# Transformer block with two attention branches, cross-attention and grouped mixture-of-experts

A Trainium2 kernel in Tile, and a series of changes to it. Each change is traced through the code, then its result is given.

The kernel runs one transformer block over 256 tokens, with 4 KiB activation tiles in the 21 `a4` slots of `big` and 16 KiB weight tiles in `wpool`. Dense products split each operand into a high and a low part and accumulate three matmuls per pair in PSUM, with the weight halves passing through `whl`, three slots each for the high and the low parts. `Pump` interleaves Python generators that evacuate PSUM, apply rotary terms and run attention, so that their instructions are traced between the matmuls of `slab`. The router then places tokens into 32 slots per expert; groups of four experts are gathered, multiplied and scattered back, and a `tc.If` branch handles experts with more than 32 tokens. Tile derives the semaphores and gives out slots, and a tile's slot returns only after its last accessor.

## The inputs

The reference program's inputs, by name, type and shape:

~~~text
x: float32 [1, 256, 2048]
mem: float32 [1, 256, 2048]
positions: int32 [1, 256]
g_mix: float32 [1, 2048]
w_in: float32 [1, 2048, 9752]
cmp_pe_k: float32 [1, 32, 128]
cmp_w1_k: float32 [1, 4096, 128]
cmp_w2_k: float32 [1, 128, 128]
cmp_pe_v: float32 [1, 32, 128]
cmp_w1_v: float32 [1, 4096, 128]
cmp_w2_v: float32 [1, 128, 128]
w_br_nsa: float32 [1, 1024, 2048]
w_br_sb: float32 [1, 1024, 2048]
w_o: float32 [1, 2048, 2048]
g_cross: float32 [1, 2048]
g_mem: float32 [1, 2048]
w_cq: float32 [1, 2048, 512]
w_ck: float32 [1, 2048, 512]
w_cv: float32 [1, 2048, 512]
w_co: float32 [1, 512, 2048]
g_moe: float32 [1, 2048]
w_rg: float32 [1, 2048, 4]
b_rg: float32 [1, 4]
w_re: float32 [1, 2048, 32]
b_re: float32 [1, 32]
w_eg: float32 [1, 4, 8, 2048, 512]
w_eu: float32 [1, 4, 8, 2048, 512]
w_ed: float32 [1, 4, 8, 512, 2048]
g_final: float32 [2048]
~~~

## The kernel

This version passes the check below. Parts that the changes do not touch are left out, as marked.

~~~python
import math
from collections import deque
from contextlib import ExitStack
from functools import partial
import ml_dtypes
import numpy as np
import concourse.bass as bass
import concourse.tile as tile
from concourse import mybir
from concourse._compat import with_exitstack
F32 = mybir.dt.float32
F32R = mybir.dt.float32r
BF = mybir.dt.bfloat16
I32 = mybir.dt.int32
AF = mybir.ActivationFunctionType
OP = mybir.AluOpType
AX = mybir.AxisListType
P = 128
D = 2048
T = 256
NEG = -1e30
EPS = 1e-6
SCALE = 128.0 ** -0.5
NE = 32
SL = 32
NG = NE // 4
TWO_PI_PARTS = 6
MANUAL = False
WARM = 9
WARM0 = 9
def _pi_parts():
    r, parts = 2.0 * math.pi, []
    for _ in range(TWO_PI_PARTS - 1):
        e = math.floor(math.log2(r)) - 5
        c = math.floor(r / 2.0 ** e) * 2.0 ** e
        parts.append(c)
        r -= c
    parts.append(r)
    return parts
_CST = {}
def _constants():
    p = np.arange(P)[:, None]
    c = np.arange(P)[None, :]
    parts = [
        ("ident", (p == c).astype(np.float32)),
        ("lneg", np.where(p >= c, -1.0, 0.0)),
# ... lines 47 to 61 left out
def _constants_bf():
    p = np.arange(P)[:, None]
    c = np.arange(P)[None, :]
    blk = np.arange(16)[None, :]
    parts = [p == c, np.where(c > p, NEG, 0.0), np.where(p >= c, NEG, 0.0), p < c, np.ones((P, P))]
    e, f = np.arange(8)[:, None], np.arange(8)[None, :]
    ahead = np.concatenate([f < e, f > e], 1).reshape(1, P)
    parts.append(np.broadcast_to(ahead, (P, P)))
    parts += [np.where((blk < 15) & (16 * blk + 31 <= p + i * P), 0.0, NEG) for i in range(2)]
    return np.ascontiguousarray(np.concatenate(parts, 1).astype(ml_dtypes.bfloat16))
_CST_ARRAY = _constants()
_CSTB_ARRAY = _constants_bf()
class Pump:
    def __init__(self, banks):
        self.queue, self.active, self.done = deque(), [], set()
        self.banks, self.width = banks, 2
    def add(self, gen, name=None):
        self.queue.append((gen, name))
    def now(self, gen, name=None):
        self.active.insert(0, (gen, name, True))
    def step(self):
        while self.queue and sum(not x[2] for x in self.active) < self.width:
            self.active.append((*self.queue.popleft(), False))
        for it in list(self.active):
            try:
                next(it[0])
            except StopIteration:
                self.active.remove(it)
                self.done.add(it[1])
    def until(self, *names):
        for _ in range(4000):
            if all(n in self.done for n in names):
                return
            self.step()
        raise RuntimeError(f"never done: {names}")
    def wait(self, *names):
        while not all(n in self.done for n in names):
            yield
    def take(self, n=1):
        while self.banks < n:
            yield
        self.banks -= n
    def give(self, n=1):
        self.banks += n
@with_exitstack
def tile_block(ctx: ExitStack, tc: tile.TileContext, A, out, stop=None, dbg=None):
    nc = tc.nc
    mm = nc.tensor.matmul
    V, S = nc.vector, nc.scalar
    manual = ctx.enter_context(ExitStack())
    if MANUAL:
        manual.enter_context(tc.manual_schedule())
    cst = ctx.enter_context(tc.tile_pool(name="cst", bufs=1))
    gap = ctx.enter_context(tc.tile_pool(name="gap", bufs=1))
    big = ctx.enter_context(tc.tile_pool(name="big", bufs=21))
    wpool = ctx.enter_context(tc.tile_pool(name="wpool", bufs=4))
    ps = ctx.enter_context(tc.tile_pool(name="ps", bufs=4, space=bass.MemoryType.PSUM))
    sm = ctx.enter_context(tc.tile_pool(name="sm", bufs=4))
    rt = ctx.enter_context(tc.tile_pool(name="rt", bufs=1))
    gap2 = ctx.enter_context(tc.tile_pool(name="gap2", bufs=1))
    gapr = ctx.enter_context(tc.tile_pool(name="gapr", bufs=1, side="right"))
    for pool, n in ((gap, 40), (gap2, 72), (gapr, 56)):
        pool.tile([P, n], F32, name="gap")
    att_stack, whl_stack = ExitStack(), ExitStack()
    att = att_stack.enter_context(tc.tile_pool(name="att", bufs=2))
    whl = whl_stack.enter_context(tc.tile_pool(name="whl", bufs=3, side="right"))
    pump = Pump(4)
    def a4(shape, dt, name):
        return big.tile(shape, dt, name=name, tag="a4")
    def wload(ap, pool=None):
        t = (pool or wpool).tile(list(ap.shape), F32, name="w", tag="w")
        nc.sync.dma_start(t, ap)
        return t
    def tap(name, ap):
        if dbg is not None and "d_" + name in dbg:
            nc.sync.dma_start(dbg["d_" + name], ap)
    def psum(tag, name="pt"):
        return ps.tile([P, 512], F32, name=name, tag=tag)
    def tok(i):
        return slice(i * P, (i + 1) * P)
    def split(hi, lo, src, scale=None):
        if scale is None:
            S.copy(hi, src)
            V.tensor_tensor(lo, src, hi.bitcast(F32), op=OP.subtract)
        else:
            S.activation(hi, src, AF.Copy, scale=scale)
            V.scalar_tensor_tensor(lo, src, scale, hi.bitcast(F32), op0=OP.mult, op1=OP.subtract)
    gains = cst.tile([P, 4, 16], F32, name="gains")
    ct = cst.tile([P, _CST_ARRAY.shape[1]], F32, name="ct")
    ctb = cst.tile([P, _CSTB_ARRAY.shape[1]], BF, name="ctb")
    pos_i = cst.tile([P, 2], I32, name="pos_i")
    gw = att.tile([P, 16, 24], F32, name="gw", tag="sba")
    peT = cst.tile([P, 2, 32], F32, name="peT")
    w2 = cst.tile([P, 2, P], F32, name="w2")
    wr = cst.tile([P, 16, 36], F32, name="wr")
    br = cst.tile([P, 36], F32, name="br")
    def load_small():
        nc.sync.dma_start(ct, A["cst"])
        nc.sync.dma_start(ctb, A["cstb"])
        nc.sync.dma_start(pos_i, A["pos"])
        nc.sync.dma_start(peT, A["peT"])
        nc.sync.dma_start(w2, A["w2"])
        nc.sync.dma_start(gw, A["w_g"])
        nc.sync.dma_start(wr, A["w_r"])
        nc.sync.dma_start(br, A["b_r"].to_broadcast([P, 36]))
    def C(n):
        o, w = _CST[n]
        return ct[:, o:o + w]
# ... lines 170 to 174 left out
    def split_next():
# ... lines 176 to 182 left out
        wh = whl.tile([P, 2, 512], F32R, name="wh")
        wl = whl.tile([P, 2, 512], F32R, name="wl")
        j = 4 * (c % 2) + 2 * hh
        split(wh, wl, raw[c // 2][:, j:j + 2])
        halves[n] = (wh, wl)
    def next_half():
        n = st["used"]
        st["used"] += 1
        while st["split"] <= n + 2 and st["split"] < 2 * nchunks:
            split_next()
        return halves.pop(n)
    count = [0]
    def k_steps(acc, q, L, last):
        for hh in range(2):
            wh, wl = next_half()
            hi, lo = L
            for jj in range(2):
                j = 2 * hh + jj
                for i in range(2):
                    mm(acc[i], hi[:, j, tok(i)], wh[:, jj], start=q + j == 0, stop=False)
                    mm(acc[i], hi[:, j, tok(i)], wl[:, jj], start=False, stop=False)
                    mm(acc[i], lo[:, j, tok(i)], wh[:, jj], start=False, stop=last and j == 3)
                pump.step()
    def evacuate(acc, finish, name):
        me = f"slab{count[0]}"
        count[0] += 1
        def run():
            yield from finish(acc)
            pump.done.add(me)
        pump.now(run(), name)
    def slab(nq, L, finish, name, pre=None):
        if count[0] >= 2:
            pump.until(f"slab{count[0] - 2}")
        acc = [psum("acc", "acc") for _ in range(2)]
        for q in range(nq):
            if pre:
                pre(q)
            k_steps(acc, q, L[q], q == nq - 1)
        evacuate(acc, finish, name)
    def rstd_of(ss, name, keep):
        v = sm.tile([P, 2], F32, name="rv")
        V.tensor_scalar(v, ss, 1.0 / D, EPS, op0=OP.mult, op1=OP.add)
        r = keep.tile([P, 2], F32, name=name)
        S.activation(r, v, AF.Sqrt)
        V.reciprocal(r, r)
        t = sm.tile([P, 2], F32, name="rt")
        V.tensor_tensor(t, r, r, op=OP.mult)
        V.tensor_tensor(t, t, v, op=OP.mult)
        V.tensor_scalar(t, t, -0.5, 1.5, op0=OP.mult, op1=OP.add)
        V.tensor_tensor(r, r, t, op=OP.mult)
        return r
    def row_stats(name, res, key):
        ss = sm.tile([P, 2, 2], F32, name="ss")
        rows = wload(A[key])
        yield
        for h in range(2):
            for i in range(2):
                junk = att.tile([P, 1024], BF, name="junk", tag="nat")
                S.activation(junk, rows[:, h, i], AF.Square, accum_out=ss[:, i, h:h + 1])
                yield
        s2 = sm.tile([P, 2], F32, name="s2")
# ... lines 244 to 246 left out
    R = {}
    identb, causb, strb, befb, oneb, aheadb = (ctb[:, x * P:x * P + P] for x in range(6))
    cmpb = ctb[:, 6 * P:].rearrange("p (i c) -> p i c", i=2)
    cosx = cst.tile([P, 2, 32], F32, name="cosx")
    sinx = cst.tile([P, 2, 32], F32, name="sinx")
    def tables():
        pos_f = sm.tile([P, 2], F32, name="pos_f", bufs=1)
        V.tensor_copy(pos_f, pos_i)
        ang = sm.tile([P, 2, 16], F32, name="ang", bufs=1)
        for i in range(2):
            V.tensor_scalar(ang[:, i], C("inv"), pos_f[:, i:i + 1], None, op0=OP.mult)
        yield
        nrot = sm.tile([P, 2, 16], F32, name="nrot", bufs=1)
        V.tensor_scalar(nrot, ang, 1.0 / (2.0 * math.pi), None, op0=OP.mult)
        V.tensor_scalar(nrot, nrot, 12582912.0, 12582912.0, op0=OP.add, op1=OP.subtract)
        for c in _pi_parts():
            V.scalar_tensor_tensor(ang, nrot, -float(c), ang, op0=OP.mult, op1=OP.add)
            yield
        V.tensor_scalar(ang, ang, 3.1415925, -3.1415925, op0=OP.min, op1=OP.max)
# ... lines 266 to 271 left out
    def scales():
        yield from row_stats("rx", R, "x_nat")
        R["rxs"] = cst.tile([P, 2], F32, name="rxs")
        V.tensor_scalar(R["rxs"], R["rx"], SCALE, None, op0=OP.mult)
        R["nrx"] = cst.tile([P, 2], F32, name="nrx")
        V.tensor_scalar(R["nrx"], R["rx"], -1.0, None, op0=OP.mult)
    def natural(acc, scale, n=512):
        nat = att.tile([P, 512], F32, name="nat")
        S.activation(nat[:, :n], acc, AF.Copy, scale=scale)
        return nat
    def rope(nat, i, nh):
        x = nat[:, :nh * P].rearrange("p (h d) -> p h d", h=nh)
        t1 = att.tile([P, 4, 32], F32, name="rope1")
        t2 = att.tile([P, 4, 32], F32, name="rope2")
        cb = cosx[:, i, None, :].to_broadcast([P, nh, 32])
        V.tensor_tensor(t1[:, :nh], x[:, :, 0:32], cb, op=OP.mult)
        for a, b in ((0, 16), (16, 0)):
            sb = sinx[:, i, None, a:a + 16].to_broadcast([P, nh, 16])
            V.tensor_tensor(t2[:, :nh, a:a + 16], x[:, :, b:b + 16], sb, op=OP.mult)
        V.tensor_tensor(x[:, :, 0:32], t1[:, :nh], t2[:, :nh], op=OP.add)
    def to_T(nat, n, dst, i):
        yield from pump.take()
        tp = psum("att", "tp")
        for x in range(n):
            nc.tensor.transpose(tp[:, tok(x)], nat[:, tok(x)], ident)
        yield
        V.tensor_copy(dst[:, :, tok(i)], tp[:, :n * P].rearrange("p (h t) -> p h t", h=n))
        pump.give()
    kvcT = a4([P, 4, T], F32, "kvcT")
    def fin_kvc(acc):
        yield from pump.wait("scales", "tables")
        for i in range(2):
            nat = natural(acc[i], R["rx"][:, i:i + 1])
            yield
            rope(nat, i, 2)
            yield
            yield from to_T(nat, 4, kvcT, i)
    kcT = cst.tile([P, 2, 16], F32, name="kcT")
    vc = cst.tile([16, 2, P], F32, name="vc")
    def compress():
        hid = []
        for b in range(2):
# ... lines 314 to 324 left out
            for h in range(2):
                w = att.tile([P, 16, P], F32, name="PT1", tag="PT1", bufs=1)
# ... lines 327 to 332 left out
            hs = att.tile([P, P], F32, name="hs")
# ... lines 334 to 338 left out
            e = sm.tile([P, 32], F32, name="he")
# ... lines 340 to 342 left out
            hd = sm.tile([P, 32], F32, name="hd")
# ... lines 344 to 357 left out
    def fin_kv(c):
        def fin(acc):
            yield from pump.wait("scales", "tables")
            for i in range(2):
                nat = natural(acc[i][:, :256], R["rx"][:, i:i + 1], 256)
                S.activation(vsw[:, i, c * 256:c * 256 + 256], acc[i][:, 256:], AF.Copy, scale=R["rx"][:, i:i + 1])
                if c == 0:
                    pump.give()
                yield
                rope(nat, i, 2)
                yield
                yield from to_T(nat, 2, kswT[:, 2 * c:2 * c + 2], i)
        return fin
    def fin_T(dst, scale, roped):
        def fin(acc):
            for i in range(2):
                nat = natural(acc[i], R[scale][:, i:i + 1])
                yield
                if roped:
                    rope(nat, i, 4)
                    yield
                yield from to_T(nat, 4, dst, i)
        return fin
    def fin_nat(dst, scale):
        def fin(acc):
            for i in range(2):
                S.activation(dst[:, i], acc[i], AF.Copy, scale=R[scale][:, i:i + 1])
                yield
        return fin
    gn = cst.tile([P, 2, 24], F32, name="gn")
    def head_gates():
# ... lines 389 to 398 left out
        gc = att.tile([64, T], F32, name="gc", bufs=1)
# ... lines 400 to 409 left out
    OA = [(a4([P, 4, T], F32R, "oh"), a4([P, 4, T], F32R, "ol")) for _ in range(2)]
    QN = [None, None]
    unit = {}
    def cmp_part(kv, i):
# ... lines 414 to 422 left out
        m = sm.tile([P, 4], F32, name="cm")
        V.tensor_reduce(out=m, in_=cv, axis=AX.X, op=OP.max, negate=True)
        pc = sm.tile([P, 4, 16], F32, name="pc")
# ... lines 426 to 429 left out
        den = sm.tile([P, 4], F32, name="cden")
# ... lines 431 to 441 left out
        pcT = att.tile([16, 512], F32, name="pcT", bufs=1)
# ... lines 443 to 445 left out
    def sel_head(kv, i, hh):
# ... lines 447 to 449 left out
        if hh == 0:
            yield from pump.wait(("pv", kv - 1, i) if kv else "compress")
            unit[kv, i, "PT"] = att.tile([P, nb, 4, P], F32, name=f"PT{i}", tag=f"PT{i}", bufs=1)
        PT = unit[kv, i, "PT"]
# ... lines 454 to 459 left out
        m = sm.tile([P, 2], F32, name="m")
        V.tensor_reduce(out=m, in_=sv, axis=AX.X, op=OP.max, negate=True)
        pn = att.tile([P, 2, T], F32, name="pn", bufs=3)
        den = sm.tile([P, 2], F32, name="den")
# ... lines 464 to 480 left out
    def pv_part(kv, i):
        nb = 2 * (i + 1)
        yield from pump.wait(("cmp", kv, i), *((kv, i, hh) for hh in range(4)))
        yield from pump.take()
        PT = unit[kv, i, "PT"]
# ... lines 486 to 494 left out
    def add_nsa(kv):
        for i in range(2):
            pump.add(cmp_part(kv, i), ("cmp", kv, i))
            for hh in range(4):
                pump.add(sel_head(kv, i, hh), (kv, i, hh))
            pump.add(pv_part(kv, i), ("pv", kv, i))
    OB = [None, None]
    KQV = [None, None]
    def sb_pair(g, pr):
        yield from pump.wait(f"sk{g}", f"sq{g}", f"sv{g}")
        if g or pr:
            yield from pump.wait(("sb", g, 0) if pr else ("sb", 0, 1))
        kT, qT, v = KQV[g]
        yield from pump.take(2)
        if pr == 0:
            OB[g] = (a4([P, 4, T], F32R, "oh"), a4([P, 4, T], F32R, "ol"))
        Z, AT = [], []
# ... lines 512 to 520 left out
        E = att.tile([P, 2, 384], F32, name="sbe", bufs=1)
# ... lines 522 to 535 left out
        for x in range(2):
            AT.append(att.tile([P, 384], F32, name="sba", tag="sba"))
# ... lines 538 to 543 left out
        for x in range(2):
            hh = 2 * pr + x
            mm(ov[:, x], v[:, 0, tok(hh)], AT[x][:, :T], start=True, stop=False, skip_group_check=True)
            mm(ov[:, x, P:], v[:, 1, tok(hh)], AT[x][:, T:], start=False, stop=True, skip_group_check=True)
        yield
        oh, ol = OB[g]
        split(oh[:, 2 * pr:2 * pr + 2], ol[:, 2 * pr:2 * pr + 2], ov)
        pump.give()
    XL = []
    def xT_split(t, q, gi, L):
        L.append((a4([P, 4, T], F32R, "xhi"), a4([P, 4, T], F32R, "xlo")))
        for j in range(4):
            k = 4 * q + j
            split(L[q][0][:, j], L[q][1][:, j], t[:, j], gains[:, gi, k:k + 1])
            yield
    nc.sync.dma_start(gains, A["gains"])
    warm = sm.tile([P, 2], F32, name="rv")
    nc.gpsimd.memset(warm, 0.0)
    S.activation(warm, warm, AF.Square)
    zt = a4([P, 512], BF, "zt")
    nc.gpsimd.memset(zt, 0.0)
    wp = psum("acc", "wp")
    for _ in range(WARM0):
        mm(wp, zt[:, :P], zt, start=True, stop=True)
    xt = [a4([P, 4, T], F32, "xt") for _ in every]
    raw[0] = wpool.tile([P, 8, 512], F32, name="w", tag="w")
    for a, b, c in ((0, 0, 2), (1, 0, 1), (1, 1, 2), (0, 2, 4), (1, 2, 4), (1, 4, 8)):
        nc.sync.dma_start((raw[0] if a else xt[0])[:, b:c], (A["dense"] if a else A["xT"])[0][:, b:c])
    for q in range(1, 4):
        nc.sync.dma_start(xt[q], A["xT"][q])
        raw[q] = wload(A["dense"][q])
    w0 = [(whl.tile([P, 2, 512], F32R, name="wh"), whl.tile([P, 2, 512], F32R, name="wl")) for _ in range(2)]
    for j, _ in enumerate(xT_split(xt[0], 0, 0, XL)):
        n, jj = divmod(j, 2)
        split(w0[n][0][:, jj], w0[n][1][:, jj], raw[0][:, j])
    halves[0], halves[1] = w0
    st["split"] = 2
    def x_rest():
        for q in range(1, 4):
            yield from xT_split(xt[q], q, 0, XL)
    first = [psum("acc", "acc") for _ in range(2)], [psum("att", "acc") for _ in range(2)]
    pump.banks -= 2
# ... lines 586 to 605 left out
    for g in range(2):
# ... lines 607 to 610 left out
        for pr in range(2):
            pump.add(sb_pair(g, pr), ("sb", g, pr))
    def fin_gate(dst):
        def fin(acc):
            for i in range(2):
                S.activation(dst[:, i], acc[i], AF.Sigmoid, scale=R["rx"][:, i:i + 1])
            yield
        return fin
    GA = []
# ... lines 620 to 623 left out
    def fin_ya(s):
        def fin(acc):
            for i in range(2):
                V.tensor_tensor(GA[s][:, i], GA[s][:, i], acc[i], op=OP.mult)
            yield
        return fin
# ... lines 630 to 632 left out
    ML = []
    def fin_yb(s, gb):
        def fin(acc):
            mh, ml = a4([P, 4, T], F32R, "mh"), a4([P, 4, T], F32R, "ml")
            ML.append((mh, ml))
            for i in range(2):
                V.tensor_tensor(gb[:, i], gb[:, i], acc[i], op=OP.mult)
                V.tensor_tensor(GA[s][:, i], GA[s][:, i], gb[:, i], op=OP.add)
                yield
                yield from pump.take()
                tp = psum("att", "tp")
                for h in range(4):
                    nc.tensor.transpose(tp[:, tok(h)], GA[s][:, i, tok(h)], ident)
                yield
                split(mh[:, :, tok(i)], ml[:, :, tok(i)], tp.rearrange("p (h t) -> p h t", h=4))
                pump.give()
                yield
# ... lines 650 to 655 left out
    ss1 = cst.tile([P, 2, 4], F32, name="ss1")
    def squares(xr, ss, s, acc):
        for i in range(2):
            S.activation(acc[i], xr[:, i], AF.Square, accum_out=ss[:, i, s:s + 1])
    def turn(xr, pr):
        tp = psum("att", "tp").rearrange("p (a t) -> p a t", a=2)
        for a in range(2):
            for i in range(2):
                nc.tensor.transpose(tp[:, a, tok(i)], xr[:, i, tok(2 * pr + a)], ident)
        return tp
    def fin_o(s, xr):
        def fin(acc):
            for i in range(2):
                V.tensor_tensor(xr[:, i], xr[:, i], acc[i], op=OP.add)
            yield
            ch, cl = a4([P, 4, T], F32R, "ch"), a4([P, 4, T], F32R, "cl")
            for pr in range(2):
                yield from pump.take()
                tp = turn(xr, pr)
                yield
                for a in range(2):
                    j = 2 * pr + a
                    split(ch[:, j], cl[:, j], tp[:, a], gains[:, 1, 4 * s + j:4 * s + j + 1])
                pump.give()
            CL.append((ch, cl))
            squares(xr, ss1, s, acc)
# ... lines 682 to 690 left out
    def mem_T():
        mt = wload(A["memT"])
        for q in range(4):
            yield from xT_split(mt[:, q], q, 2, MX)
            pump.done.add(f"mx{q}")
        yield from row_stats("rm", R, "mem_nat")
    def x_scale():
        s2 = sm.tile([P, 2], F32, name="s2")
        V.tensor_reduce(out=s2, in_=ss1, axis=AX.X, op=OP.add)
        yield
        r1 = rstd_of(s2, "r1", cst)
        R["r1s"] = cst.tile([P, 2], F32, name="r1s")
        V.tensor_scalar(R["r1s"], r1, SCALE, None, op0=OP.mult)
    def fin_cq(acc):
        yield from x_scale()
        yield from fin_T(qcT, "r1s", False)(acc)
    def fin_ck(acc):
        yield from pump.wait("mem")
        yield from fin_T(kmT, "rm", False)(acc)
    pump.add(mem_T(), "mem")
    slab(4, CL, fin_cq, "cq", pre=lambda q: pump.until(f"o{q}"))
    slab(4, MX, fin_ck, "ck", pre=lambda q: pump.until(f"mx{q}"))
    OC = (a4([P, 4, T], F32R, "oh"), a4([P, 4, T], F32R, "ol"))
    early = {}
    def lent(ap):
        wt = [[a4([P, 2, 512], F32, "wa") for _ in range(2)] for _ in range(2)]
        for a in range(2):
            for h in range(2):
                nc.sync.dma_start(wt[a][h], ap[:, a, 2 * h:2 * h + 2])
        return lambda a, j: wt[a][j // 2][:, j % 2]
    early[6] = lent(A["w_gu"][0, 3])
    def cross(hh):
        yield from pump.wait("cq", "ck")
        yield from pump.take()
        sp = psum("att", "sp").rearrange("p (i s) -> p i s", i=2)
        for i in range(2):
            mm(sp[:, i], qcT[:, hh, tok(i)], kmT[:, hh], start=True, stop=True)
        yield
        m = sm.tile([P, 2], F32, name="m")
        V.tensor_reduce(out=m, in_=sp, axis=AX.X, op=OP.max, negate=True)
        pn = att.tile([P, 2, T], F32, name="pn", bufs=3)
        den = sm.tile([P, 2], F32, name="den")
# ... lines 733 to 746 left out
        if hh == 0:
            unit["x"] = att.tile([P, 4, 2, T], F32, name="PT1", tag="PT1", bufs=1)
# ... lines 749 to 760 left out
    for hh in range(4):
        pump.add(cross(hh), ("x", hh))
    slab(4, MX, fin_nat(vm, "rm"), "cv")
    pump.until(*(("x", hh) for hh in range(4)))
    ss2 = cst.tile([P, 2, 4], F32, name="ss2")
    whole, parts = [slice(0, 512)], [slice(0, 256), slice(256, 512)]
    s2 = sm.tile([P, 2], F32, name="s2")
    V.tensor_scalar(s2, OC[0][:, 3, 0:2].bitcast(F32), 0.0, None, op0=OP.is_gt)
    S.activation(s2, s2, AF.Sqrt)
    pump.banks -= 1
    lp = psum("att", "lp")
    X2 = X1
    NT = []
    def logits(s):
        for j in range(4):
            k = 4 * s + j
            for i in range(2):
                mm(lp[:, i * 36:i * 36 + 36], NT[s][:, j, tok(i)], wr[:, k], start=k + i == 0, stop=k == 15,
                   skip_group_check=True)
    def fin_co(s):
        xr = X2[s]
        def fin(acc):
            for c in parts if s == 3 else whole:
                for i in range(2):
                    V.tensor_tensor(xr[:, i, c], xr[:, i, c], acc[i][:, c], op=OP.add)
            if s == 3:
                squares(xr, ss2, s, acc)
            yield
            NT.append(a4([P, 4, T], F32, "nt"))
            yield from pump.take(2)
            TP = [turn(xr, pr) for pr in range(2)]
            if s == 3:
                logits(2)
            else:
                yield
            for pr in range(2):
                V.tensor_tensor(NT[s][:, 2 * pr:2 * pr + 2], TP[pr],
                                gains[:, 3, 4 * s + 2 * pr:4 * s + 2 * pr + 2, None].to_broadcast([P, 2, T]), op=OP.mult)
            pump.give(2)
            if s < 3:
                squares(xr, ss2, s, acc)
            if s != 2:
                yield
                logits(s)
        return fin
    att_stack.close()
    wleft = ctx.enter_context(tc.tile_pool(name="wleft", bufs=2))
    early[7] = lent(A["w_gu"][1, 3])
    for s in every:
        slab(1, [OC], fin_co(s), f"co{s}")
    pump.until(*(f"co{s}" for s in every))
    early[9] = lent(A["w_gu"][3, 0])
    s2 = sm.tile([P, 2], F32, name="s2")
    V.tensor_reduce(out=s2, in_=ss2, axis=AX.X, op=OP.add)
    r2 = rstd_of(s2, "r2", cst)
    def r_(shape, name):
        return rt.tile(shape, F32, name=name)
    def bc(ap, axis, shape):
        return ap.unsqueeze(axis).to_broadcast(shape)
    lg = r_([P, 2, 36], "lg")
    for i in range(2):
        V.scalar_tensor_tensor(lg[:, i], lp[:, i * 36:i * 36 + 36], r2[:, i:i + 1], br, op0=OP.mult, op1=OP.add)
    wp = psum("acc", "wp")
    mm(wp[:36, :72], lg[:, 0], lg.rearrange("p i e -> p (i e)"), start=True, stop=True)
    for _ in range(WARM):
        mm(wp, identb, ctb[:, :512], start=True, stop=True)
    def first_max(src, n, name):
        m = r_([P, 2], name + "m")
        V.tensor_reduce(out=m, in_=src, axis=AX.X, op=OP.max)
        q = r_([P, 2, n], name + "q")
        V.tensor_tensor(q, src, bc(m, 2, [P, 2, n]), op=OP.is_equal)
        dsc = bc(C("desc")[:, :n], 1, [P, 2, n])
        V.tensor_tensor(q, q, dsc, op=OP.mult)
        f = r_([P, 2], name + "f")
        V.tensor_reduce(out=f, in_=q, axis=AX.X, op=OP.max)
        V.tensor_tensor(q, dsc, bc(f, 2, [P, 2, n]), op=OP.is_equal)
        return m, q
    gm, og = first_max(lg[:, :, 0:4], 4, "g")
    og4 = bc(og, 3, [P, 2, 4, 8])
    ein4 = r_([P, 2, 4, 8], "ein4")
    ein = r_([P, 2, 8], "ein")
    V.tensor_tensor(ein4, lg[:, :, 4:36].rearrange("p i (g e) -> p i g e", g=4), og4, op=OP.mult)
    V.tensor_reduce(out=ein, in_=ein4.rearrange("p i g e -> p i e g"), axis=AX.X, op=OP.add)
    cmp = a4([P, 2, 8, 16], F32, "gs")
    for h, op in enumerate((OP.is_ge, OP.is_gt)):
        V.tensor_tensor(cmp[:, :, :, 8 * h:8 * h + 8], bc(ein, 2, [P, 2, 8, 8]), bc(ein, 3, [P, 2, 8, 8]), op=op)
    V.tensor_tensor(cmp, cmp, bc(aheadb.rearrange("p (e f) -> p e f", e=8), 1, [P, 2, 8, 16]), op=OP.mult)
    place = r_([P, 2, 8], "place")
    V.tensor_reduce(out=place, in_=cmp, axis=AX.X, op=OP.add)
    sel = rt.tile([P, 2, 4, 8], BF, name="sel")
    for i in range(2):
        V.scalar_tensor_tensor(sel[:, i], bc(place[:, i], 1, [P, 4, 8]), 2.0, bc(og[:, i], 2, [P, 4, 8]),
                               op0=OP.is_lt, op1=OP.mult)
    sel = sel.rearrange("p i g e -> p i (g e)")
    rk = psum("acc", "rk")
    mm(rk[:, 0:32], befb, sel[:, 0], start=True, stop=True)
    mm(rk[:, 32:64], oneb, sel[:, 0], start=True, stop=False)
    mm(rk[:, 32:64], befb, sel[:, 1], start=False, stop=True)
    mm(wp[:, :64], identb, sel.rearrange("p i e -> p (i e)"), start=True, stop=True)
    for _ in range(2):
        mm(wp, identb, ctb[:, :512], start=True, stop=True)
    slot = r_([P, 2, 32], "slot")
    V.scalar_tensor_tensor(slot, rk[:, :64].rearrange("p (i e) -> p i e", i=2), 1.0, sel, op0=OP.add, op1=OP.mult)
    comb4 = r_([P, 2, 4, 8], "comb")
    comb = comb4.rearrange("p i g e -> p i (g e)")
    most_i = rt.tile([P, 1], I32, name="most_i")
    count_i = rt.tile([P, 32], I32, name="count_i")
    def combine():
        eg = r_([P, 2, 4], "eg")
        V.tensor_tensor(eg, lg[:, :, 0:4], bc(gm, 2, [P, 2, 4]), op=OP.subtract)
        S.activation(eg, eg, AF.Exp)
        pg = r_([P, 2], "pg")
        V.tensor_reduce(out=pg, in_=eg, axis=AX.X, op=OP.add)
        o1, o2, m1, w2e = r_([P, 2, 8], "o1"), r_([P, 2, 8], "o2"), r_([P, 2], "m1"), r_([P, 2], "w2e")
        V.tensor_scalar(o1, place, 0.0, None, op0=OP.is_equal)
        V.tensor_reduce(out=m1, in_=ein, axis=AX.X, op=OP.max)
        V.tensor_scalar(o2, place, 1.0, None, op0=OP.is_equal)
        V.tensor_tensor(ein, ein, o2, op=OP.mult)
        V.tensor_reduce(out=w2e, in_=ein, axis=AX.X, op=OP.add)
        V.tensor_tensor(w2e, w2e, m1, op=OP.subtract)
        S.activation(w2e, w2e, AF.Exp)
        w1e = r_([P, 2], "w1e")
        V.scalar_tensor_tensor(w1e, w2e, 1.0, pg, op0=OP.add, op1=OP.mult)
        V.reciprocal(w1e, w1e)
        V.tensor_tensor(w2e, w2e, w1e, op=OP.mult)
        V.tensor_tensor(o1, o1, bc(w1e, 2, [P, 2, 8]), op=OP.mult)
        V.tensor_tensor(o2, o2, bc(w2e, 2, [P, 2, 8]), op=OP.mult)
        V.tensor_tensor(o1, o1, o2, op=OP.add)
        V.tensor_tensor(comb4, bc(o1, 2, [P, 2, 4, 8]), og4, op=OP.mult)
        rk = psum("acc", "rk")
        for i in range(2):
            mm(rk[:, 64:96], oneb, sel[:, i], start=i == 0, stop=i == 1)
        V.tensor_copy(count_i, rk[:, 64:96])
        most = r_([P, 1], "most")
        V.tensor_reduce(out=most, in_=rk[:, 64:96], axis=AX.X, op=OP.max)
        V.tensor_copy(most_i, most)
    if stop == "front":
        combine()
        for s in every:
            nc.sync.dma_start(dbg["x2"][:, :, s], X2[s])
        nc.sync.dma_start(dbg["lg"], lg)
        nc.sync.dma_start(dbg["comb"], comb)
        nc.sync.dma_start(dbg["slot"], slot)
        whl_stack.close()
        return
    whl_stack.close()
    wright = ctx.enter_context(tc.tile_pool(name="wright", bufs=1, side="right"))
    mo = ctx.enter_context(tc.tile_pool(name="mo", bufs=2, side="right"))
    slots = [wpool] * 2 + [wleft] * 2 + [wpool] * 2 + [wright]
    loaded, taken = [0], [0]
    def wnext(ap):
        n = loaded[0]
        loaded[0] += 1
        if n in early:
            return early[n]
        p = slots[taken[0] % len(slots)]
        taken[0] += 1
        t = wload(ap, p)
        return lambda a, j: t[:, a, j]
    XT, YS = {}, []
    def gather_unit(g, u):
        if u == 0:
            XT[g] = ([], mo.tile([P, 2, 4, SL], F32, name="pg_", bufs=1))
            for i in range(2):
                for e in range(4):
                    V.tensor_scalar(XT[g][1][:, i, e], C("iota"), slot[:, i, 4 * g + e:4 * g + e + 1],
                                    r2[:, i:i + 1], op0=OP.is_equal, op1=OP.mult)
        L, pg_ = XT[g]
        if u % 2 == 0:
            L.append(a4([P, 8, P], F32, "xt"))
        gp = psum("att", "gx").rearrange("p (a t) -> p a t", a=4)
        for a in range(4):
            for i in range(2):
                mm(gp[:, a], X2[u][:, i, tok(a)], pg_[:, i].rearrange("p e s -> p (e s)"), start=i == 0, stop=i == 1)
        V.tensor_tensor(L[u // 2][:, 4 * (u % 2):4 * (u % 2) + 4], gp,
                        gains[:, 3, 4 * u:4 * u + 4, None].to_broadcast([P, 4, P]), op=OP.mult)
    def scatter(g, pT, ds, s, c):
        if len(YS) == s:
            YS.append(a4([P, 2, 512], F32, "y"))
        for i in range(2):
            yp = psum("att", "yp")[:, c]
            for x in range(2):
                mm(yp, pT[:, i], ds[:, x], start=x == 0, stop=x == 1)
            V.tensor_tensor(YS[s][:, i, c], (X2 if g == 0 else YS)[s][:, i, c], yp, op=OP.add)
        if g == NG - 1:
            measure(s, c)
    ss3 = rt.tile([P, 2, 5], F32, name="ss3")
    GF, YG = [], []
    def final_gains():
        rows = [a4([1, 1024], F32, "gs") for _ in range(2)]
        for h in range(2):
            nc.gpsimd.dma_start(rows[h], A["g_final"][:, h * 1024:(h + 1) * 1024])
        for h in range(2):
            GF.append(a4([P, 2, 512], F32, "gf"))
            for x in range(2):
                gp = psum("att", "gp")
                mm(gp, C("nones")[0:1], rows[h][:, x * 512:(x + 1) * 512], start=True, stop=True)
                S.activation(GF[h][:, x], gp, AF.Copy, scale=-1.0)
        YG.extend(a4([P, 2, 512], F32, "yg") for _ in every)
    def measure(s, c):
        col = 4 if c.start else s
        for i in range(2):
            junk = psum("att", "junk")
            S.activation(junk[:, c], YS[s][:, i, c], AF.Square, accum_out=ss3[:, i, col:col + 1])
        for i in range(2):
            nc.gpsimd.tensor_tensor(YG[s][:, i, c], YS[s][:, i, c], GF[s // 2][:, s % 2, c], op=OP.mult)
    def placing(g):
        pcm = mo.tile([P, 2, 4, SL], F32, name="pcm", bufs=1)
        for i in range(2):
            for e in range(4):
                z = 4 * g + e
                V.tensor_scalar(pcm[:, i, e], C("iota"), slot[:, i, z:z + 1], comb[:, i, z:z + 1],
                                op0=OP.is_equal, op1=OP.mult)
        tq = psum("att", "tq")
        for i in range(2):
            nc.tensor.transpose(tq[:, tok(i)], pcm[:, i].rearrange("p e s -> p (e s)"), ident)
        pT = mo.tile([P, 2, P], F32R, name="pT")
        V.tensor_scalar(pT.rearrange("p a b -> p (a b)"), tq[:, :T], 0.0, None, op0=OP.is_gt)
        cw = mo.tile([P, 1], F32, name="cw")
        V.tensor_reduce(out=cw, in_=tq[:, :T], axis=AX.X, op=OP.add)
        return pT, cw
    pend = deque()
    for g in range(NG):
# ... lines 984 to 986 left out
        H = []
        for y in range(2):
            gu = psum("acc", "gu")
            for q in every:
# ... lines 991 to 993 left out
                for j in range(4):
                    k = 4 * q + j
                    for b in range(4):
                        e = 2 * y + b // 2
                        mm(gu[SL * b:SL * b + SL], XT[g][0][k // 8][:, k % 8, SL * e:SL * e + SL], w[b // 2](b % 2, j),
                           start=k == 0, stop=k == 15)
                if pend:
                    scatter(*pend.popleft())
            if y == 0:
                gs2 = a4([P, 2, 512], F32, "gs")
            gs = gs2[:, y]
            S.copy(gs, gu)
            if y == 0:
                if g == 0:
                    combine()
                pT, cw = placing(g)
            tp = psum("att", "tp").rearrange("p (f e a s) -> p f e a s", f=4, e=2, a=2)
            for f in range(4):
                nc.tensor.transpose(tp[:, f].rearrange("p e a s -> p (e a s)"), gs[:, tok(f)], ident)
            h = mo.tile([P, 4, 2, SL], F32, name="h", bufs=3)
            S.activation(h, tp[:, :, :, 0], AF.Silu)
            V.tensor_tensor(h, h, tp[:, :, :, 1], op=OP.mult)
            H.append(h)
        if last:
            V.tensor_scalar(ss3[:, 0, 0:1], H[1][:, 0, 0, 0:1], 0.0, None, op0=OP.is_gt)
            S.activation(ss3[:, 1, 0:1], ss3[:, 0, 0:1], AF.Sqrt)
        for s, c in ((s, c) for s in every for c in (parts if last and s == 3 else whole)):
            if last and s == 3:
                wl4 = wnext(A["w_dl"][c.start // 256])
                wd = [partial(wl4, e) for e in range(4)]
            else:
                w2e = [wnext(A["w_dn"][2 * g + y, s]) for y in range(2)]
                wd = [partial(w2e[e // 2], e % 2) for e in range(4)]
            dd = psum("acc", "dd")[:, c]
            for f in range(4):
                for e in range(4):
                    mm(dd[SL * e:SL * e + SL], H[e // 2][:, f, e % 2], wd[e](f), start=f == 0, stop=f == 3)
            if not last and c.start == 0:
                gather_unit(g + 1, s)
            ds = a4([P, 2, 512], F32R, "ds")[:, :, c]
# ... lines 1034 to 1037 left out
    scatter(*pend.popleft())
    manual.close()
    full = nc.values_load(most_i[0:1, 0:1], min_val=0, max_val=T)
    with tc.If(full > SL):
        over = mo.tile([P, 2, 32], F32, name="over")
        V.tensor_scalar(over, slot, float(SL), None, op0=OP.is_gt)
        V.tensor_tensor(over, over, comb, op=OP.mult)
        dg = mo.tile([P, 2, P], F32, name="pT")
        tmp = mo.tile([P, 2], F32, name="tmp", bufs=1)
        for i in range(2):
            V.tensor_scalar(dg[:, i], ident, r2[:, i:i + 1], None, op0=OP.mult)
        XA = []
        for q in range(4):
            xt = a4([P, 4, T], F32, "xt")
            for j in range(4):
                gp = psum("att", "gx")
                for i in range(2):
                    mm(gp[:, tok(i)], X2[q][:, i, tok(j)], dg[:, i], start=True, stop=True)
                S.activation(xt[:, j], gp[:, :T], AF.Copy, scale=gains[:, 3, 4 * q + j:4 * q + j + 1])
            XA.append(xt)
        pairs = count_i.rearrange("p (z x) -> p z x", x=2)
        over2 = over.rearrange("p i (z x) -> p i z x", x=2)
        gu2 = A["w_gu"].rearrange("(z x) q p k j c -> z x q p (k j) c", x=2)
        dn2 = A["w_dn"].rearrange("z s p x f c -> z x s p f c")
        for x in range(2):
            with tc.For_i(0, NE // 2, 1) as z:
                here = nc.values_load(pairs[0:1, bass.ds(z, 1), x], min_val=0, max_val=T)
                with tc.If(here > SL):
                    co = mo.tile([P, 2], F32, name="co")
                    for i in range(2):
                        V.tensor_copy(co[:, i:i + 1], over2[:, i, bass.ds(z, 1), x])
                    gu = [psum("acc", "gu") for _ in range(4)]
                    for q in range(4):
                        w = wpool.tile([P, 8, 512], F32, name="w", tag="w")
                        nc.sync.dma_start(w, gu2[bass.ds(z, 1), x, q].rearrange("o p j c -> (o p) j c"))
                        for b in range(2):
                            for j in range(4):
                                for i in range(2):
                                    mm(gu[2 * b + i], XA[q][:, j, tok(i)], w[:, 4 * b + j],
                                       start=q + j == 0, stop=q + j == 6)
                    GS, HT = a4([P, 2, 512], F32, "gs"), a4([P, 2, 512], F32, "ds")
# ... lines 1079 to 1086 left out
                    for s in every:
                        w = wpool.tile([P, 4, 512], F32, name="w", tag="w")
# ... lines 1089 to 1098 left out
    s2 = sm.tile([P, 2], F32, name="s2")
# ... lines 1100 to 1105 left out
_IN_ORDER = [1024, 1536, 0, 512, 2048, 3608, 2584, 4632, 4120, 3096, 5144] + [5656 + 512 * s for s in range(8)]
def layout(inputs):
    f = {k: np.asarray(v) for k, v in inputs.items()}
    cc = np.ascontiguousarray
    def slabs(w, cols):
        k = w.shape[0] // 512
        return np.stack([cc(w[:, c:c + 512].reshape(k, 4, P, 512).transpose(0, 2, 1, 3)) for c in cols])
    def halves(x):
        return cc(x.reshape(2, P, 2, 1024).transpose(1, 2, 0, 3))
    def tr(x):
        return cc(x.T.reshape(4, 4, P, T).transpose(0, 2, 1, 3))
# ... lines 1117 to 1131 left out
    A = {
# ... lines 1133 to 1151 left out
def kernel(**inputs):
    import concourse.bacc as _bacc
    from concourse.bass_utils import run_bass_kernel_spmd as _run
    arrays = layout(inputs)
    nc = _bacc.Bacc("TRN2", target_bir_lowering=False, num_devices=1, dynamic_dma_scratch_size=2048)
    A = {n: nc.dram_tensor("in_" + n, a.shape, mybir.dt.from_np(a.dtype), kind="ExternalInput").ap()
         for n, a in arrays.items()}
    out = nc.dram_tensor("out", (2, P, D), F32, kind="ExternalOutput").ap()
    with tile.TileContext(nc) as tc:
        tile_block(tc, A, out)
    r = _run(nc, [{"in_" + n: a for n, a in arrays.items()}], core_ids=[0])
    return r.results[0]["out"].reshape(1, T, D)
~~~

## The check

Each version is built for the chip and then run in the instruction-level simulator with its race detector on. The run must end, and the outputs must be finite and agree with the reference within bounds. A version can fail by a data race (a PSUM bank conflict among them), a semaphore race, a deadlock, NaN or inf, wrong values, a read of memory that it has not written, or a refusal by the build. The simulator fills memory that was never written with NaN and refuses most reads of bytes that still belong to an earlier tile. Tile gives a tile its slot at its first write; tiles of one tag take their slots in the order in which the code first writes them, while other ready work may be reordered; a deadlock over slots is found when the kernel is built.

## Change 1, to the kernel above

~~~diff
--- before.py
+++ after.py
@@ -26,7 +26,7 @@
 NG = NE // 4
 TWO_PI_PARTS = 6
 MANUAL = False
-WARM = 9
+WARM = 7
 WARM0 = 9
 def _pi_parts():
     r, parts = 2.0 * math.pi, []
@@ -120,7 +120,7 @@
     rt = ctx.enter_context(tc.tile_pool(name="rt", bufs=1))
     gap2 = ctx.enter_context(tc.tile_pool(name="gap2", bufs=1))
     gapr = ctx.enter_context(tc.tile_pool(name="gapr", bufs=1, side="right"))
-    for pool, n in ((gap, 40), (gap2, 72), (gapr, 56)):
+    for pool, n in ((gap, 40), (gap2, 80), (gapr, 56)):
         pool.tile([P, n], F32, name="gap")
     att_stack, whl_stack = ExitStack(), ExitStack()
     att = att_stack.enter_context(tc.tile_pool(name="att", bufs=2))
@@ -560,12 +560,13 @@
     warm = sm.tile([P, 2], F32, name="rv")
     nc.gpsimd.memset(warm, 0.0)
     S.activation(warm, warm, AF.Square)
+    xw = wpool.tile([P, 16, T], F32, name="w", tag="w")
+    xt = [xw[:, 4 * q:4 * q + 4] for q in every]
     zt = a4([P, 512], BF, "zt")
     nc.gpsimd.memset(zt, 0.0)
     wp = psum("acc", "wp")
     for _ in range(WARM0):
         mm(wp, zt[:, :P], zt, start=True, stop=True)
-    xt = [a4([P, 4, T], F32, "xt") for _ in every]
     raw[0] = wpool.tile([P, 8, 512], F32, name="w", tag="w")
     for a, b, c in ((0, 0, 2), (1, 0, 1), (1, 1, 2), (0, 2, 4), (1, 2, 4), (1, 4, 8)):
         nc.sync.dma_start((raw[0] if a else xt[0])[:, b:c], (A["dense"] if a else A["xT"])[0][:, b:c])
@@ -712,8 +713,9 @@
     slab(4, MX, fin_ck, "ck", pre=lambda q: pump.until(f"mx{q}"))
     OC = (a4([P, 4, T], F32R, "oh"), a4([P, 4, T], F32R, "ol"))
     early = {}
-    def lent(ap):
-        wt = [[a4([P, 2, 512], F32, "wa") for _ in range(2)] for _ in range(2)]
+    def lent(ap, pool=None):
+        wt = [[(pool if pool and a and h else big).tile([P, 2, 512], F32, name="wa", tag="a4") for h in range(2)]
+              for a in range(2)]
         for a in range(2):
             for h in range(2):
                 nc.sync.dma_start(wt[a][h], ap[:, a, 2 * h:2 * h + 2])
@@ -810,6 +812,11 @@
         slab(1, [OC], fin_co(s), f"co{s}")
     pump.until(*(f"co{s}" for s in every))
     early[9] = lent(A["w_gu"][3, 0])
+    whl_stack.close()
+    wright = ctx.enter_context(tc.tile_pool(name="wright", bufs=1, side="right"))
+    more = ctx.enter_context(tc.tile_pool(name="more", bufs=1, side="right"))
+    early[10] = lent(A["w_gu"][2, 1], more)
+    mo = ctx.enter_context(tc.tile_pool(name="mo", bufs=1))
     s2 = sm.tile([P, 2], F32, name="s2")
     V.tensor_reduce(out=s2, in_=ss2, axis=AX.X, op=OP.add)
     r2 = rstd_of(s2, "r2", cst)
@@ -835,13 +842,15 @@
         V.tensor_reduce(out=f, in_=q, axis=AX.X, op=OP.max)
         V.tensor_tensor(q, dsc, bc(f, 2, [P, 2, n]), op=OP.is_equal)
         return m, q
+    one = rt.tile([P, 64], F32, name="one", tag="one")
+    nc.gpsimd.memset(one, 1.0)
     gm, og = first_max(lg[:, :, 0:4], 4, "g")
     og4 = bc(og, 3, [P, 2, 4, 8])
     ein4 = r_([P, 2, 4, 8], "ein4")
     ein = r_([P, 2, 8], "ein")
     V.tensor_tensor(ein4, lg[:, :, 4:36].rearrange("p i (g e) -> p i g e", g=4), og4, op=OP.mult)
     V.tensor_reduce(out=ein, in_=ein4.rearrange("p i g e -> p i e g"), axis=AX.X, op=OP.add)
-    cmp = a4([P, 2, 8, 16], F32, "gs")
+    cmp = mo.tile([P, 2, 8, 16], F32, name="cmp", tag="pcm")
     for h, op in enumerate((OP.is_ge, OP.is_gt)):
         V.tensor_tensor(cmp[:, :, :, 8 * h:8 * h + 8], bc(ein, 2, [P, 2, 8, 8]), bc(ein, 3, [P, 2, 8, 8]), op=op)
     V.tensor_tensor(cmp, cmp, bc(aheadb.rearrange("p (e f) -> p e f", e=8), 1, [P, 2, 8, 16]), op=OP.mult)
@@ -860,18 +869,21 @@
     for _ in range(2):
         mm(wp, identb, ctb[:, :512], start=True, stop=True)
     slot = r_([P, 2, 32], "slot")
-    V.scalar_tensor_tensor(slot, rk[:, :64].rearrange("p (i e) -> p i e", i=2), 1.0, sel, op0=OP.add, op1=OP.mult)
+    V.scalar_tensor_tensor(slot, rk[:, :64].rearrange("p (i e) -> p i e", i=2), one[:, 0:1], sel, op0=OP.add, op1=OP.mult)
     comb4 = r_([P, 2, 4, 8], "comb")
     comb = comb4.rearrange("p i g e -> p i (g e)")
     most_i = rt.tile([P, 1], I32, name="most_i")
     count_i = rt.tile([P, 32], I32, name="count_i")
     def combine():
-        eg = r_([P, 2, 4], "eg")
+        room = rt.tile([P, 64], F32, name="room", tag="one")
+        def cut(a, n):
+            return room[:, a:a + 2 * n].rearrange("p (i e) -> p i e", i=2)
+        eg = cut(0, 4)
         V.tensor_tensor(eg, lg[:, :, 0:4], bc(gm, 2, [P, 2, 4]), op=OP.subtract)
         S.activation(eg, eg, AF.Exp)
-        pg = r_([P, 2], "pg")
+        pg = room[:, 8:10]
         V.tensor_reduce(out=pg, in_=eg, axis=AX.X, op=OP.add)
-        o1, o2, m1, w2e = r_([P, 2, 8], "o1"), r_([P, 2, 8], "o2"), r_([P, 2], "m1"), r_([P, 2], "w2e")
+        o1, o2, m1, w2e = cut(16, 8), cut(32, 8), room[:, 10:12], room[:, 12:14]
         V.tensor_scalar(o1, place, 0.0, None, op0=OP.is_equal)
         V.tensor_reduce(out=m1, in_=ein, axis=AX.X, op=OP.max)
         V.tensor_scalar(o2, place, 1.0, None, op0=OP.is_equal)
@@ -879,7 +891,7 @@
         V.tensor_reduce(out=w2e, in_=ein, axis=AX.X, op=OP.add)
         V.tensor_tensor(w2e, w2e, m1, op=OP.subtract)
         S.activation(w2e, w2e, AF.Exp)
-        w1e = r_([P, 2], "w1e")
+        w1e = room[:, 14:16]
         V.scalar_tensor_tensor(w1e, w2e, 1.0, pg, op0=OP.add, op1=OP.mult)
         V.reciprocal(w1e, w1e)
         V.tensor_tensor(w2e, w2e, w1e, op=OP.mult)
@@ -901,11 +913,7 @@
         nc.sync.dma_start(dbg["lg"], lg)
         nc.sync.dma_start(dbg["comb"], comb)
         nc.sync.dma_start(dbg["slot"], slot)
-        whl_stack.close()
         return
-    whl_stack.close()
-    wright = ctx.enter_context(tc.tile_pool(name="wright", bufs=1, side="right"))
-    mo = ctx.enter_context(tc.tile_pool(name="mo", bufs=2, side="right"))
     slots = [wpool] * 2 + [wleft] * 2 + [wpool] * 2 + [wright]
     loaded, taken = [0], [0]
     def wnext(ap):
@@ -918,13 +926,15 @@
         t = wload(ap, p)
         return lambda a, j: t[:, a, j]
     XT, YS = {}, []
+    def hot(dst, g, weight):
+        shape = [P, 2, 4, SL]
+        V.tensor_tensor(dst, bc(bc(C("iota"), 1, [P, 4, SL]), 1, shape), bc(slot[:, :, 4 * g:4 * g + 4], 3, shape),
+                        op=OP.is_equal)
+        V.tensor_tensor(dst, dst, weight, op=OP.mult)
     def gather_unit(g, u):
         if u == 0:
             XT[g] = ([], mo.tile([P, 2, 4, SL], F32, name="pg_", bufs=1))
-            for i in range(2):
-                for e in range(4):
-                    V.tensor_scalar(XT[g][1][:, i, e], C("iota"), slot[:, i, 4 * g + e:4 * g + e + 1],
-                                    r2[:, i:i + 1], op0=OP.is_equal, op1=OP.mult)
+            hot(XT[g][1], g, bc(bc(r2, 2, [P, 2, 4]), 3, [P, 2, 4, SL]))
         L, pg_ = XT[g]
         if u % 2 == 0:
             L.append(a4([P, 8, P], F32, "xt"))
~~~

The change keeps `xt` in a `wpool` tile, closes `whl_stack` earlier, preloads `early[10]` partly from a new pool `more`, makes `mo` a left-side single-buffer pool, and builds `pg_` through `hot`. Two things are to be checked: whether `xw` and `raw[0]` to `raw[3]` can pass through the four `wpool` slots without a circular wait, and whether the 21 `a4` slots suffice while `early[10]` is held.

`xw` is `[P, 16, T]` in F32, 16 KiB per partition, the size of a `[P, 8, 512]` tile. Five tiles of tag `w` are first written in the order `xw`, `raw[0]`, `raw[1]`, `raw[2]`, `raw[3]`; four take the slots and `raw[3]` waits. `raw[0]` holds four halves. Two are split into `w0`; the other two go through `split_next` into `whl`, whose three slots per tag make the fourth half wait for the matmuls on half 0. Those need `XL[0]`, split from `xt[0]`, and every `xt` load is issued before the load of `raw[3]`. No reader of `raw[0]` needs `raw[3]`, so a slot returns.

While `early[10]` is held, `X2` counts four slots, `early[6]`, `early[7]` and `early[9]` four each, and `early[10]` three, since `a and h` sends one tile to `more`: 19. `OC` and `NT` return after matmuls that need no expert weight, and `cmp` lies in `mo`. `XT[0][0]` adds two, which makes 21. The next tile, `gs2`, is written by `S.copy(gs, gu)` after the `y == 0` matmuls, the last readers of `early[6]` and `early[7]`, so eight slots are back by then. The single `pT` slot of `mo` returns as well: a group before the last has four `s` steps, and the `scatter` still pending after them is traced in the `q` steps of the next `y == 0`, before the next `placing`.

Verdict: it passes the check.

Result: the version passed the check.

## Change 2, on top of change 1

~~~diff
--- before.py
+++ after.py
@@ -26,7 +26,7 @@
 NG = NE // 4
 TWO_PI_PARTS = 6
 MANUAL = False
-WARM = 7
+WARM = 9
 WARM0 = 9
 def _pi_parts():
     r, parts = 2.0 * math.pi, []
@@ -975,12 +975,8 @@
         for i in range(2):
             nc.gpsimd.tensor_tensor(YG[s][:, i, c], YS[s][:, i, c], GF[s // 2][:, s % 2, c], op=OP.mult)
     def placing(g):
-        pcm = mo.tile([P, 2, 4, SL], F32, name="pcm", bufs=1)
-        for i in range(2):
-            for e in range(4):
-                z = 4 * g + e
-                V.tensor_scalar(pcm[:, i, e], C("iota"), slot[:, i, z:z + 1], comb[:, i, z:z + 1],
-                                op0=OP.is_equal, op1=OP.mult)
+        pcm = mo.tile([P, 2, 4, SL], F32, name="pcm", tag="pcm")
+        hot(pcm, g, bc(comb[:, :, 4 * g:4 * g + 4], 3, [P, 2, 4, SL]))
         tq = psum("att", "tq")
         for i in range(2):
             nc.tensor.transpose(tq[:, tok(i)], pcm[:, i].rearrange("p e s -> p (e s)"), ident)
@@ -1020,7 +1016,7 @@
             tp = psum("att", "tp").rearrange("p (f e a s) -> p f e a s", f=4, e=2, a=2)
             for f in range(4):
                 nc.tensor.transpose(tp[:, f].rearrange("p e a s -> p (e a s)"), gs[:, tok(f)], ident)
-            h = mo.tile([P, 4, 2, SL], F32, name="h", bufs=3)
+            h = mo.tile([P, 4, 2, SL], F32, name="h", bufs=2)
             S.activation(h, tp[:, :, :, 0], AF.Silu)
             V.tensor_tensor(h, h, tp[:, :, :, 1], op=OP.mult)
             H.append(h)
~~~

The change sets `WARM` to 9, builds `pcm` with `hot` under the tag it shares with `cmp`, and reduces the buffers of `h` from three to two. Two things are to be checked: whether both `h` tiles of a group are fully read before the next group's tiles need their slots, and whether `hot` fills `pcm` with the same values of `slot` and `comb` as the per-expert loop.

Tag `h` now has two slots, and a group writes two tiles, one per `y`, collected in `H`. Their last readers are the group's `dd` matmuls, which take `H[e // 2][:, f, e % 2]` for every `s`. The next group's first `h` is written by `S.activation(h, tp[:, :, :, 0], AF.Silu)` after its own `y == 0` matmuls, later in the code than all those `dd` matmuls. They need `w_dn` weights, an `acc` bank and the old `H`, nothing of the new `h`. The old slot therefore returns, and each write waits only for earlier work.

The per-expert loop set element (i, e, s) of `pcm` to (`iota`[s] == `slot`[i, 4g+e]) times `comb`[i, 4g+e]. `hot` broadcasts `iota` over i and e, and `slot[:, :, 4 * g:4 * g + 4]` over s; its `OP.is_equal` gives 0 or 1. The second `V.tensor_tensor` multiplies in place by `comb`, broadcast over s: the same 256 products per partition. `combine()` writes `comb` before `placing(0)`. In the single `pcm` slot, `cmp` was last read when `place` was reduced, and each `pcm` is last read by its two transposes.

Verdict: it passes the check.

Result: the version passed the check.

## Change 3, to the kernel above

~~~diff
--- before.py
+++ after.py
@@ -712,8 +712,9 @@
     slab(4, MX, fin_ck, "ck", pre=lambda q: pump.until(f"mx{q}"))
     OC = (a4([P, 4, T], F32R, "oh"), a4([P, 4, T], F32R, "ol"))
     early = {}
-    def lent(ap):
-        wt = [[a4([P, 2, 512], F32, "wa") for _ in range(2)] for _ in range(2)]
+    def lent(ap, pool=None):
+        wt = [[(pool if pool and a and h else big).tile([P, 2, 512], F32, name="wa", tag="a4") for h in range(2)]
+              for a in range(2)]
         for a in range(2):
             for h in range(2):
                 nc.sync.dma_start(wt[a][h], ap[:, a, 2 * h:2 * h + 2])
@@ -771,20 +772,17 @@
     lp = psum("att", "lp")
     X2 = X1
     NT = []
-    def logits(s):
+    def logits(s, halves=range(2)):
         for j in range(4):
-            k = 4 * s + j
-            for i in range(2):
-                mm(lp[:, i * 36:i * 36 + 36], NT[s][:, j, tok(i)], wr[:, k], start=k + i == 0, stop=k == 15,
+            c = 4 * s + j
+            for i in halves:
+                mm(lp[:, i * 36:i * 36 + 36], NT[s][:, j, tok(i)], wr[:, c], start=c + i == 0, stop=c == 15,
                    skip_group_check=True)
     def fin_co(s):
         xr = X2[s]
         def fin(acc):
-            for c in parts if s == 3 else whole:
-                for i in range(2):
-                    V.tensor_tensor(xr[:, i, c], xr[:, i, c], acc[i][:, c], op=OP.add)
-            if s == 3:
-                squares(xr, ss2, s, acc)
+            for i in range(2):
+                V.tensor_tensor(xr[:, i], xr[:, i], acc[i], op=OP.add)
             yield
             NT.append(a4([P, 4, T], F32, "nt"))
             yield from pump.take(2)
~~~

The change gives `lent` an optional pool and `logits` an optional `halves` argument, and makes `fin_co` add whole rows for every `s`, without the separate `s == 3` branch before the first `yield`. Two things are to be checked: whether `logits` starts and stops the accumulation in `lp` on the right matmuls, and whether every column of `ss2` is written before the `V.tensor_reduce` into `s2` reads it.

Every call of `logits` passes only `s`, so `halves` is `range(2)` and `c` runs over 0 to 15. `start` is true once, at `c + i == 0`. The Trainium skill's page on PSUM states that such a matmul clears the written bits of the whole bank on the quadrants it writes, so the first matmul into columns 36 to 71 overwrites and later ones add. `logits(2)` is called at `s == 3` before `logits(3)`, and `stop` falls on `c == 15`. The sums in `lp` are right. `lent` receives no `pool` and still allocates from `big`.

`ss2` is `[P, 2, 4]` and is written only by `squares`, column `s` for both `i`. The call that remains in `fin_co` stands under `if s < 3:`, so columns 0, 1 and 2 are written, six of eight values per partition. The `if s == 3:` that remains runs `logits(2)` alone. Column 3 has no writer, and `pump.until` adds none. `V.tensor_reduce(out=s2, in_=ss2, axis=AX.X, op=OP.add)` reads all four columns. On a chip, whatever column 3 held would enter `s2` and `r2`, so the harm is real there too.

Verdict: it reads memory that it has not written, or goes out of bounds.

Result: the version read memory that it had not written, or went out of bounds.

~~~text
RuntimeError: Attempt to read data for sbuf tensor ss2_5637 (id: 824) accessed memory that's partially uninitialized
~~~
